# A change to a kernel

A Trainium2 kernel in raw Bass. Each change is traced through the code before it is run; then its result is given, and at the end why.

## The inputs

From the reference program:

~~~python
D_MODEL = 2048
BATCH = 1
SEQ = 256
DEPTH = 1
N_HEADS = 16
QK_NOPE_DIM = 128
QK_ROPE_DIM = 64
QK_HEAD_DIM = QK_NOPE_DIM + QK_ROPE_DIM
V_HEAD_DIM = 128
Q_LORA_RANK = 512
KV_LORA_RANK = 512
ROPE_THETA = 10000.0
Q_BLOCK = 128
POOL_WINDOWS = (2, 4, 8, 16)
POOL_GROUPS = 4
POOL_GROUP_DIM = D_MODEL // 8
POOL_WIDTH = POOL_GROUPS * POOL_GROUP_DIM
N_BRANCHES = 2
D_FF = (8 * D_MODEL + 3 * 256 - 1) // (3 * 256) * 256
EPS = 1e-6
IN_SPLITS = (Q_LORA_RANK, KV_LORA_RANK, QK_ROPE_DIM, POOL_WIDTH, N_BRANCHES * D_MODEL)
D_IN = sum(IN_SPLITS)
CHUNK = 64
SB_HEADS = 8
SB_HEAD_DIM = 128
SB_WIDTH = SB_HEADS * SB_HEAD_DIM
SGU_GROUPS = 8
SGU_GROUP_DIM = 128
SGU_WIDTH = SGU_GROUPS * SGU_GROUP_DIM
SGU_LEN = 128
D_FF_2 = 4 * D_MODEL
IN_COLS = 3 * SB_WIDTH + 2 * SGU_WIDTH + 2 * D_MODEL
_drawn_inputs = setup_inputs
def setup_inputs(seed=0):
    out = dict(first_inputs(seed))
    for name, value in second_inputs(seed + 1).items():
        if name != "x":
            out[name + "_2"] = value
    return out
def setup_inputs(seed=0):
    import zlib
    import numpy as np
    out = dict(_drawn_inputs(seed))
    spreads = {}
    factors = {'attn_norm_g': 4.413,
     'b_gate': 8.0,
     'q_a_norm_g': 8.0,
     'kv_a_norm_g': 8.0,
     'q_norm_g': 8.0,
     'k_norm_g': 8.0,
     'pool_scale': 14.532,
     'ffn_norm_g': 12.816,
     'g_q_2': 200.0,
     'g_k_2': 200.0,
     'sgu_ln_g_2': 38.384,
     'sgu_ln_b_2': 200.0,
     'b_spatial_2': 31.616,
     'g_mix_2': 5.24,
     'g_ff_2': 8.0}
    for name, (base, spread) in spreads.items():
        noise = np.random.default_rng([zlib.crc32(name.encode()), seed]).standard_normal(out[name].shape)
        drawn = base * np.exp(spread * noise) if base else spread * noise
        out[name] = __import__('jax').numpy.asarray(drawn.astype(out[name].dtype))
    for name, factor in factors.items():
        out[name] = (out[name] * factor).astype(out[name].dtype)
    return out
~~~

## The kernel

This version passes the check below. Parts that the changes do not touch are left out, as marked.

~~~python
import numpy as np
import concourse.bass as bass
from concourse import mybir
F32 = mybir.dt.float32
F32R = mybir.dt.float32r
I32 = mybir.dt.int32
ALU = mybir.AluOpType
ACT = mybir.ActivationFunctionType
AX = mybir.AxisListType
P = 128
TOK = 2
S = TOK * P
D = 2048
KC = D // P
N = 512
EPS = 1e-6
Q_RANK, KV_RANK, ROPE, POOL = 512, 512, 64, 1024
NOPE, VDIM, HEADS = 128, 128, 16
QK = NOPE + ROPE
# ... lines 20 to 24 left out
COL_POOL = COL_KR + ROPE
COL_GATE = COL_POOL + POOL
PAIRS = HEADS // 2
# ... lines 28 to 104 left out
    def pair(self, p):
        return (self.panel0 + p) % 2
def two_blocks(nc, x, positions, attn_norm_g, w_in, b_gate, q_a_norm_g, w_q_b, kv_a_norm_g, w_kv_b,
# ... lines 108 to 118 left out
    xres = place("xres", [P, TOK, D])
# ... lines 120 to 140 left out
    k_rope = place("k_rope", [P, 2, S])
# ... lines 142 to 146 left out
    def part(start, *shape):
        size = int(np.prod(shape))
        ap = arena[:, start:start + size]
        if len(shape) == 2:
            return ap.rearrange("p (a b) -> p a b", a=shape[0])
        if len(shape) == 3:
            return ap.rearrange("p (a b c) -> p a b c", a=shape[0], b=shape[1])
        return ap
# ... lines 155 to 160 left out
    q_rows = part(0, TOK, 2, QK)
    k_rows = part(768, TOK, 2, QK)
    v_rows = part(1536, TOK, 2, VDIM)
# ... lines 164 to 175 stand in the diff
    gain_k = part(5312, QK)
    bias = part(5504, N)
# ... lines 178 to 228 left out
    pairs = [nc.alloc_psum_tensor(f"pair{i}", [P, TOK, N], F32) for i in range(2)]
    aux = nc.alloc_psum_tensor("aux", [P, 4, N], F32)
    third = aux[:, 2:4, :]
    tail_bank = [pairs[1][:, 0, :], pairs[1][:, 1, :], aux[:, 0, :]]
    sem = nc.alloc_semaphore
# ... lines 234 to 237 left out
    evac_done = sem("evac_done")
# ... lines 239 to 255 left out
    lhs_hi_ready = sem("lhs_hi_ready")
    lhs_ready = sem("lhs_ready")
# ... lines 258 to 270 left out
    gate_out = sem("gate_out")
    q_sq = sem("q_sq")
# ... lines 273 to 278 stand in the diff
    exp_done = sem("exp_done")
    p_ready = sem("p_ready")
    p_turned = sem("p_turned")
    p_copied = sem("p_copied")
    av_done = sem("av_done")
    av_stored = sem("av_stored")
# ... lines 285 to 290 left out
    moving = sem("moving")
# ... lines 292 to 316 left out
    def token_rows(ap):
        return ap.rearrange("(t p) n -> p t n", p=P)
    block = nc.Block()
    with block:
        @block.sync
        def _(sp):
            def load(at, p, w, col, row0=0, groups=None):
                kch, n = at.panels[p]
                for g in range(kch // 4) if groups is None else groups:
                    k = 2 * g
                    sp.wait_ge(lo_ready, at.gran(p, k) + 2)
                    rows = w[bass.ds(row0 + g * 4 * P, 4 * P), bass.ds(col, n)]
                    sp.dma_start(raw[:, at.raw_slot(p, k), :, 0:n],
                                 rows.rearrange("(c p) n -> p c n", p=P)
                                 ).then_inc(raw_loaded[at.raw_slot(p, k)], 16)
            def move_half(n):
                sp.wait_ge(row_flipped, n + 1)
                r, f, kq = BLOCKS[n - 2]
                sp.wait_ge(lhs_ready, 8 * f + 2 * kq + 2)
# ... lines 336 to 341 left out
            for b in range(4):
                blk = slice(b * N, (b + 1) * N)
                if b == 0:
                    sp.dma_start(xres[:, 0, blk], x[0, 0:P, blk]).then_inc(x_first, 16)
                    sp.dma_start(xres[:, 1, blk], x[0, P:S, blk]).then_inc(x_loaded[0], 16)
                else:
                    sp.dma_start(xres[:, :, blk], token_rows(x[0])[:, :, blk]).then_inc(x_loaded[b], 16)
                if b < 2:
                    rows = w1[b * 4 * P:(b + 1) * 4 * P, COL_POOL:COL_POOL + N].rearrange("(c p) n -> p c n", p=P)
                    sp.dma_start(raw[:, b, 0:2, :], rows[:, 0:2]).then_inc(raw_first[b], 16)
                    sp.dma_start(raw[:, b, 2:4, :], rows[:, 2:4]).then_inc(raw_loaded[b], 16)
                else:
                    load(at, 0, w1, COL_POOL, groups=[b])
            for p, col in enumerate((COL_POOL + N, COL_KR, 0, COL_KV)):
                load(at, p + 1, w1, col)
            with sp.Fori(0, 2) as i:
                for p in range(2):
                    load(At("pool", i), p, w_pool_o[0], i * (2 * N) + p * N)
            def sub(at, p, u):
# ... lines 361 to 378 stand in the diff
            move_half(3)
            load(at, 1, w_out[0], N, groups=[1, 2, 3])
            for p in range(2, 4):
                load(at, p, w_out[0], p * N)
            at = At("ffn_first")
            load(at, 0, w_ffn_gate[0], 0)
# ... lines 385 to 434 left out
            last = At("ffn2_last")
            for j in range(3):
                sp.wait_ge(evac_done, last.panel(5 + j) + 1 + EVAC_CREDIT)
                sp.dma_start(token_rows(out[0])[:, :, j * N:(j + 1) * N],
                             xres[:, :, j * N:(j + 1) * N]).then_inc(out_done, 16)
            for n, (t, c0, c1) in enumerate(TAIL):
                sp.wait_ge(tail_rows, n + 1)
                sp.dma_start(out[0, t * P:(t + 1) * P, c0:c1], xres[:, t, c0:c1]).then_inc(out_done, 16)
            sp.wait_ge(out_done, (3 + len(TAIL)) * 16)
        @block.gpsimd
        def _(pool):
# ... lines 446 to 468 left out
            nc.gpsimd.memset(mix[:, :, D:2 * D], 1.0).then_inc(mix_ones, 1)
            to_all(bias, b_gate[0, 0:N], "bias")
# ... lines 471 to 476 stand in the diff
                    pool.wait_ge(moved_taken, b)
                pool.sem_inc(moving, 1)
# ... lines 479 to 482 left out
            def move_rows(n):
                pool.wait_ge(row_flipped, n + 1)
                if n >= 2:
                    r, f, kq = BLOCKS[n - 2]
                    pool.wait_ge(lhs_ready, 8 * f + 2 * kq + 2)
# ... lines 488 to 519 left out
        def _(act):
            def hi(at, p, k0, k1, after_panel=None):
                for k in range(k0, k1):
                    width = at.panels[p][1] if after_panel is None else after_panel
                    act.wait_ge(raw_loaded[at.raw_slot(p, k)], at.loads(p, k))
                    act.wait_ge(gran_used, at.gran(p, k) + 1)
                    h = (at.gran0 + at.starts[p] + k) % 2
                    nc.scalar.activation(w_hi[:, at.slot(p, k), :, 0:width],
                                         raw[:, at.raw_slot(p, k), 2 * h:2 * h + 2, 0:width],
                                         ACT.Copy).then_inc(hi_ready, 1)
# ... lines 530 to 534 left out
            def squares_of(b, at=None, p=None):
                if at is not None:
                    act.wait_ge(evac_done, at.panel(p) + 1 + EVAC_CREDIT)
# ... lines 538 to 541 left out
                if b == 3:
                    act.sem_inc(sumsq, 1)
# ... lines 544 to 548 left out
            def first_half(b):
                act.wait_ge(raw_first[b], 16)
                act.wait_ge(gran_used, at.gran(0, 2 * b) + 1)
                nc.scalar.activation(w_hi[:, at.slot(0, 2 * b), :, :], raw[:, b, 0:2, :],
                                     ACT.Copy).then_inc(hi_ready, 1)
            def scaled_pieces(kq):
                for p in (2 * kq, 2 * kq + 1):
                    t = p % 2
                    act.wait_ge(scaled, p + 1)
                    nc.scalar.activation(lhs_hi[:, 4 * kq:4 * kq + 4, t * P:(t + 1) * P],
                                         mix[:, t, kq * N:(kq + 1) * N].rearrange("p (c t) -> p c t", c=4),
                                         ACT.Copy).then_inc(lhs_hi_ready, 1)
            def moved_block(n, kq, free):
                act.wait_ge(row_moved[n % 2], pool_moves(n))
                if HALVED[n]:
                    act.wait_ge(half_moved[n % 2], sp_moves(n))
                act.wait_ge(gran_used, free)
                nc.scalar.activation(hid_rows(lhs_hi, 4 * kq), turn_t[n % 2].rearrange("p a n i -> p n a i"),
                                     ACT.Copy).then_inc(lhs_hi_ready, 2)
            def refill(kq):
                nc.scalar.activation(lhs_hi[:, 4 * kq:4 * kq + 4, :], act_t[:, 4 * kq:4 * kq + 4, :],
                                     ACT.Copy).then_inc(lhs_hi_ready, 1)
# ... lines 571 to 582 left out
            act.sem_inc(gran_used, SPLIT)
# ... lines 584 to 607 left out
            def low_squares(p):
# ... lines 609 to 613 left out
                act.sem_inc(sumsq, 1)
            for p in range(2, 5):
                hi(at, p, 0, 4)
                if p == 4:
# ... lines 618 to 622 left out
                    act.sem_inc(kr_sq, 1)
# ... lines 624 to 636 left out
            nxt = At("pool")
# ... lines 638 to 649 left out
            def moved_low():
                act.wait_ge(low_moved, 512)
                for b in range(2):
                    nc.scalar.activation(hid_rows(low_hi, 4 * b), low_t[b].rearrange("p a n i -> p n a i"),
                                         ACT.Copy).then_inc(low_hi_ready, 2)
# ... lines 655 to 664 stand in the diff
                act.drain().then_inc(qk_copied, 1)
            def attend_c(u):
                act.wait_ge(max_ready, u)
                for h in range(2):
                    for t in range(TOK):
                        c = slice(0, P) if t == 0 else slice(P, 3 * P)
                        nc.scalar.activation(probs[:, h, c], probs[:, h, c], ACT.Exp,
                                             bias=row_max[:, 2 * t + h:2 * t + h + 1],
                                             accum_out=row_sum[:, 2 * t + h:2 * t + h + 1])
                act.drain().then_inc(exp_done, 1)
            def attend_d(u):
                act.wait_ge(p_turned, u)
                nc.scalar.activation(p_t, aux[:, 2:4, 0:384], ACT.Copy).then_inc(p_copied, 1)
            def attend_e(u):
                act.wait_ge(av_done, u)
                nc.scalar.activation(act_t[:, bass.ds(u * 2 - 2, 2), :],
                                     aux[:, 0, :].rearrange("p (h t) -> p h t", h=2), ACT.Copy
                                     ).then_inc(av_stored, 1)
            def rows_q(at, p, u):
# ... lines 684 to 726 stand in the diff
                for s in range(2):
                    sub(At("heads", i), 3 * s, i * 2 + (1 + s), True)
            sub(At("heads_last"), 0, PAIRS - 1, True, True)
# ... lines 730 to 736 stand in the diff
            attend_d(PAIRS)
            hi(at, 0, 12, 14)
            attend_e(PAIRS)
            act.drain()
            refill(3)
# ... lines 742 to 744 left out
            at, nxt = At("out"), At("ffn_first")
# ... lines 746 to 752 left out
            def hid_turn(b, c0=0, first=0):
                act.wait_ge(moved, (b + first) * 256 + 256)
                nc.scalar.activation(hid_rows(low_hi, c0), turn_out.rearrange("p a n i -> p n a i"),
                                     ACT.Copy).then_inc(hid_hi_ready, 1)
# ... lines 757 to 762 left out
            act.sem_inc(hid_ready, 1)
# ... lines 764 to 785 left out
            at, nxt = At("ffn_last"), At("in2")
# ... lines 787 to 813 left out
            def qk_moved(b):
                act.wait_ge(moved, 256 * (T_QK + b + 1))
                nc.scalar.activation(hid_rows(qk_t, 4 * b), turn_out.rearrange("p a n i -> p n a i"),
                                     ACT.Copy).then_inc(moved_taken, 1)
# ... lines 818 to 820 left out
            for p in range(1, 10):
# ... lines 822 to 835 left out
                elif p <= 8:
# ... lines 837 to 841 left out
                    if p == 6:
                        act.wait_ge(moved, 256 * (T_WS + 1))
                        nc.scalar.activation(ws_t.rearrange("p g (a i) -> p g a i", a=4),
                                             turn_out.rearrange("p a n i -> p n a i"),
                                             ACT.Copy).then_inc(moved_taken, 1)
# ... lines 847 to 914 left out
            at, nxt = At("out2"), At("ffn2_first")
# ... lines 916 to 944 left out
        def _(dve):
            v = nc.vector
            def lo(at, p, k0, k1, width=None):
                for k in range(k0, k1):
                    n = at.panels[p][1] if width is None else width
                    h = (at.gran0 + at.starts[p] + k) % 2
                    dve.wait_ge(hi_ready, at.gran(p, k) + 1)
                    v.tensor_tensor(w_lo[:, at.slot(p, k), :, 0:n],
                                    raw[:, at.raw_slot(p, k), 2 * h:2 * h + 2, 0:n],
                                    w_hi[:, at.slot(p, k), :, 0:n].bitcast(F32),
                                    ALU.subtract).then_inc(lo_ready, 1)
# ... lines 956 to 975 left out
            def refill(n_hi, kq):
                dve.wait_ge(lhs_hi_ready, n_hi + kq + 1)
                c = slice(4 * kq, 4 * kq + 4)
                v.tensor_tensor(lhs_lo[:, c, :], act_t[:, c, :], lhs_hi[:, c, :].bitcast(F32),
                                ALU.subtract).then_inc(lhs_ready, 2)
# ... lines 981 to 989 left out
            def moved_block(n_hi, n, kq):
                dve.wait_ge(lhs_hi_ready, n_hi + 2 * kq + 2)
                v.tensor_tensor(hid_rows(lhs_lo, 4 * kq), turn_t[n % 2].rearrange("p a n i -> p n a i"),
                                hid_rows(lhs_hi, 4 * kq).bitcast(F32), ALU.subtract).then_inc(lhs_ready, 2)
# ... lines 994 to 1054 left out
            dve.sem_inc(lo_ready, LO_CREDIT)
            dve.sem_inc(evac_done, EVAC_CREDIT)
# ... lines 1057 to 1060 left out
            for b in range(4):
# ... lines 1062 to 1067 left out
                for p in (2 * b, 2 * b + 1):
                    t = p % 2
                    dve.wait_ge(lhs_hi_ready, p + 1)
                    v.tensor_tensor(lhs_lo[:, 4 * b:4 * b + 4, t * P:(t + 1) * P],
                                    mix[:, t, b * N:(b + 1) * N].rearrange("p (c t) -> p c t", c=4),
                                    lhs_hi[:, 4 * b:4 * b + 4, t * P:(t + 1) * P].bitcast(F32),
                                    ALU.subtract).then_inc(lhs_ready, 1)
# ... lines 1075 to 1082 left out
            def low_norm(p, n_sums, n_roots, gains, rows):
# ... lines 1084 to 1090 left out
                dve.drain().then_inc(evac_done, 1)
            for p in range(1, 5):
# ... lines 1093 to 1095 left out
                if p <= 2:
# ... lines 1097 to 1101 left out
                    dve.drain().then_inc(evac_done, 1)
                if p == 2:
                    rope_tables()
                if p == 4:
# ... lines 1106 to 1110 left out
                    dve.drain().then_inc(evac_done, 1)
# ... lines 1112 to 1119 left out
            nxt = At("pool")
# ... lines 1121 to 1128 left out
            for b, rows in enumerate((cq_rows, ckv_rows)):
                v.transpose(low_x[b].rearrange("p f n i -> p n f i"),
                            rows.rearrange("p t (c d) -> p c t d", c=4)).then_inc(low_flipped, 1)
            with dve.Fori(0, 2) as i:
                at = At("pool", i)
                for p in range(2):
                    lo(at, p, 4, 8)
                    panel_done(at, p)
                    v.tensor_copy(mix[:, :, bass.ds(i * (2 * N) + p * N, N)], pairs[at.pair(p)][:]
                                  ).then_inc(evac_done, 1)
# ... lines 1139 to 1142 left out
                                    hid_rows(low_hi, 4 * b).bitcast(F32), ALU.subtract).then_inc(low_ready, 2)
                dve.drain()
# ... lines 1145 to 1157 stand in the diff
                                per_head(inv, 4, ROPE), ALU.mult)
# ... lines 1159 to 1166 stand in the diff
                dve.drain()
                v.tensor_reduce(row_max[:, 0:2], probs[:, :, 0:P], AX.X, ALU.max)
# ... lines 1169 to 1174 stand in the diff
                v.tensor_tensor(probs[:, :, 0:P], probs[:, :, 0:P],
                                row_inv[:, 0:2].unsqueeze(2).broadcast_to([P, 2, P]), ALU.mult)
                v.tensor_tensor(probs[:, :, P:3 * P], probs[:, :, P:3 * P],
                                row_inv[:, 2:4].unsqueeze(2).broadcast_to([P, 2, 2 * P]), ALU.mult)
                dve.drain().then_inc(p_ready, 1)
            def sub(at, p, u, has_last, last=False):
                if has_last:
                    attend_a(u)
                    attend_b(u)
                lo(at, p, 4, 8)
# ... lines 1185 to 1193 stand in the diff
                    v.scalar_tensor_tensor(gate_tmp[:, t, :], pairs[at.pair(p)][:, t, :], x_inv[:, t:t + 1],
                                           bias, ALU.mult, ALU.add)
# ... lines 1196 to 1204 stand in the diff
                qp = pairs[at.pair(p + 1)][:, :, 0:2 * QK].rearrange("p t (h d) -> p t h d", h=2)
                v.tensor_tensor(q_rows, qp, gain_q.unsqueeze(1).unsqueeze(1).broadcast_to([P, TOK, 2, QK]),
                                ALU.mult)
# ... lines 1208 to 1213 stand in the diff
                v.tensor_tensor(m, m, gate_tmp, ALU.mult)
                dve.wait_ge(kv_sq, u + 1)
                v.tensor_reduce(ss[:, 4:8].rearrange("p (t h) -> p t h", t=TOK), squares[:, :, :, 0:NOPE],
                                AX.X, ALU.add)
                kp = pairs[at.pair(p + 2)][:].rearrange("p t (h d) -> p t h d", h=2)[:, :, :, 0:NOPE]
# ... lines 1219 to 1225 stand in the diff
            sub(At("heads_first"), 0, 0, False)
            dve.wait_ge(mix_ones, 1)
            with dve.Fori(0, (PAIRS - 2) // 2) as i:
# ... lines 1229 to 1231 left out
            def add_branch(pair, col):
# ... lines 1233 to 1235 left out
                dve.drain().then_inc(evac_done, 1)
                v.tensor_tensor(m, m, a, ALU.add)
                dve.drain()
            def add_x(at, p, col, pair=None):
                panel_done(at, p)
                xs = xres[:, :, col:col + N]
                ps = pairs[at.pair(p) if pair is None else pair][:]
# ... lines 1243 to 1251 stand in the diff
            dve.wait_ge(av_stored, PAIRS)
            refill(8, 3)
            dve.sem_inc(side_go, 1)
# ... lines 1255 to 1267 left out
                panel_done(at, 5)
                add_branch(at.pair(5), 3 * N)
# ... lines 1270 to 1275 stand in the diff
                flip_rows(n)
                for p in range(1, 3):
# ... lines 1278 to 1286 left out
            def hid_turn(b, c0=0):
                dve.wait_ge(hid_hi_ready, b + 1)
                v.tensor_tensor(hid_rows(low_lo, c0), turn_out.rearrange("p a n i -> p n a i"),
                                hid_rows(low_hi, c0).bitcast(F32), ALU.subtract).then_inc(moved_taken, 1)
# ... lines 1291 to 1296 left out
            def silu_gate(at, p, b):
# ... lines 1298 to 1301 left out
                dve.drain().then_inc(evac_done, 1)
            def times_up(at, p, b):
# ... lines 1304 to 1307 left out
                dve.drain().then_inc(evac_done, 1)
                dve.sem_inc(hid_ready, 1)
                flip(b, by_chunk(hid))
            dve.drain()
            dve.sem_inc(side_go, 1)
# ... lines 1313 to 1336 left out
            at, nxt = At("ffn_last"), At("in2")
            block(at, NB1 - 2, True)
            dve.wait_ge(loaded["gain"], 32)
# ... lines 1340 to 1353 stand in the diff
            at = At("in2")
            dve.drain()
            dve.sem_inc(side_go, 1)
# ... lines 1357 to 1359 left out
            def qk_norm(p):
# ... lines 1361 to 1369 left out
                rows = qk_rows.rearrange("p t (h d) -> p t h d", h=4)
# ... lines 1371 to 1373 left out
                dve.drain().then_inc(evac_done, 1)
# ... lines 1375 to 1378 left out
            def panel_taken(n):
                dve.wait_ge(gelu_done, n)
                dve.sem_inc(evac_done, 1)
# ... lines 1382 to 1430 left out
            def head2(at, p, head, last=False):
# ... lines 1432 to 1460 left out
                dve.wait_ge(gate_out, head + PAIRS + 1)
                dve.sem_inc(evac_done, 1)
# ... lines 1463 to 1468 left out
            dve.wait_ge(av_stored, 2 * PAIRS)
            def mix_turn(at, i):
# ... lines 1471 to 1473 left out
                dve.drain().then_inc(evac_done, 1)
            dve.sem_inc(side_go, 1)
# ... lines 1476 to 1497 left out
            def relu_square(at, b, src):
# ... lines 1499 to 1502 left out
                dve.drain().then_inc(evac_done, 1)
                dve.sem_inc(hid_ready, 1)
# ... lines 1505 to 1527 left out
            for n, (t, c0, c1) in enumerate(TAIL):
                dve.wait_ge(tail_mm, n + 1)
                v.tensor_tensor(xres[:, t, c0:c1], xres[:, t, c0:c1], tail_bank[n][:, 0:c1 - c0], ALU.add)
# ... lines 1531 to 1537 stand in the diff
                parts = [(c, t, c0 + 2 * k + c, slice(t * P, (t + 1) * P)) for c in range(2) for t in range(TOK)]
                pe.wait_ge(hi_ready, at.gran(p, k) + 1)
# ... lines 1540 to 1545 stand in the diff
                for c, t, ch, tok in parts:
                    mm = nc.tensor.matmul(ps[:, t, 0:n], hi_t[:, ch, tok], w_lo[:, s, c, 0:n], start=False,
                                          stop=stop and 2 * k + c == kch - 1)
                mm.then_inc(gran_used, 1)
            def bank_free(at, p):
                pe.wait_ge(evac_done, at.panel(p) - 1 + EVAC_CREDIT)
            def gemm(at, p, left, c0=0, groups=None, ps=None, start=True, stop=True):
                ps = pairs[at.pair(p)] if ps is None else ps
                kch = at.panels[p][0]
                groups = range(kch // 4) if groups is None else groups
                if groups[0] == 0:
                    bank_free(at, p)
                for g in groups:
                    granule(at, p, 2 * g, left, c0, ps, start, stop)
                    granule(at, p, 2 * g + 1, left, c0, ps, start, stop)
# ... lines 1561 to 1570 stand in the diff
                        pe.wait_ge(x_first, 16)
                    else:
# ... lines 1573 to 1590 left out
            def first_granule(k):
                s = at.slot(0, k)
                ps = pairs[at.pair(0)]
                parts = [(c, t, 2 * k + c, slice(t * P, (t + 1) * P)) for t in range(TOK) for c in range(2)]
                pe.wait_ge(hi_ready, at.gran(0, k) + 1)
                for c, t, ch, tok in parts:
                    if c == 0:
                        pe.wait_ge(lhs_hi_ready, k // 2 * 2 + t + 1)
                    nc.tensor.matmul(ps[:, t, :], lhs_hi[:, ch, tok], w_hi[:, s, c, :], start=ch == 0, stop=False)
                for c, t, ch, tok in parts:
                    if c == 0:
                        pe.wait_ge(lhs_ready, k // 2 * 2 + t + 1)
                    nc.tensor.matmul(ps[:, t, :], lhs_lo[:, ch, tok], w_hi[:, s, c, :], start=False, stop=False)
                pe.wait_ge(lo_ready, at.gran(0, k) + 1 + LO_CREDIT)
                for c, t, ch, tok in parts:
                    mm = nc.tensor.matmul(ps[:, t, :], lhs_hi[:, ch, tok], w_lo[:, s, c, :], start=False,
                                          stop=ch == KC - 1)
                mm.then_inc(gran_used, 1)
# ... lines 1609 to 1618 left out
            for k in range(KC // 2):
                pe.wait_ge(lo_ready, at.gran(2, k) + 1 + LO_CREDIT)
                s = at.slot(2, k)
                for c in range(2):
# ... lines 1623 to 1625 left out
                    mm = nc.tensor.matmul(dst, w_hi[:, s, c, 0:P], lhs_lo[:, ch, :], start=False,
                                          stop=ch == KC - 1)
                mm.then_inc(gran_used, 1)
# ... lines 1629 to 1635 left out
            pe.wait_ge(evac_done, 2 + EVAC_CREDIT)
            pe.wait_ge(loaded["pool"], 32)
            for c in range(8):
# ... lines 1639 to 1641 left out
                mm = nc.tensor.matmul(dst[:, P:S], u_rows[:, 1, ch], pool_a[:, c // 2, S:S + P],
                                      start=False, stop=True)
                if c % 2:
                    mm.then_inc(pool_mm, 1)
            gemm(at, 4, wide)
            pe.wait_ge(pool_out, 1)
            for j in range(8):
                dst = aux[:, j // 2, (j % 2) * S:(j % 2 + 1) * S]
                g, d = j // 2, j % 2
                for c in range(2):
                    mm = nc.tensor.matmul(dst, w_grp[:, g, c, d * P:(d + 1) * P], act_t[:, 2 * g + c, :],
                                          start=c == 0, stop=c == 1)
                if j % 2:
                    mm.then_inc(pool_mm, 1)
            with pe.Fori(0, 2) as i:
                for p in range(2):
# ... lines 1658 to 1665 stand in the diff
                        turn(aux[:, 0, c], q_rows[:, t, h, 0:NOPE])
                        turn(aux[:, 1, c], k_rows[:, t, h, 0:NOPE])
                    c = slice(t * P, (t + 1) * P)
# ... lines 1669 to 1682 stand in the diff
                pe.wait_ge(p_ready, u)
                for h in range(2):
# ... lines 1685 to 1687 left out
            def values(u):
                pe.wait_ge(p_copied, u)
                for h in range(2):
                    dst = aux[:, 0, h * S:(h + 1) * S]
                    nc.tensor.matmul(dst, v_rows[:, 0, h, :], p_t[:, h, 0:S], start=True, stop=False)
                    mm = nc.tensor.matmul(dst[:, P:S], v_rows[:, 1, h, :], p_t[:, h, S:S + P],
# ... lines 1694 to 1716 stand in the diff
                    sub(At("heads", i), 3 * s, i * 2 + (1 + s), True)
            sub(At("heads_last"), 0, PAIRS - 1, True)
            at = At("attn_o")
            pe.wait_ge(lhs_ready, 10)
            gemm(at, 0, wide, groups=[0], stop=False)
            pe.wait_ge(lhs_ready, 12)
# ... lines 1723 to 1733 stand in the diff
            granule(at, 1, 3, wide, 0, pairs[at.pair(1)], stop=False)
            values(PAIRS)
            granule(at, 1, 4, wide, 0, pairs[at.pair(1)], stop=False)
            granule(at, 1, 5, wide, 0, pairs[at.pair(1)], stop=False)
            pe.wait_ge(lhs_ready, 16)
            for p in range(2):
                gemm(at, 2 + p, wide, KC - 4, start=False)
# ... lines 1741 to 1751 stand in the diff
                gemm(at, 1, wide)
                pe.wait_ge(moved_taken, i + 1)
                for j in range(4):
                    gemm(at, 2 + j, low)
# ... lines 1756 to 1759 left out
            pe.wait_ge(moved_taken, NB1)
# ... lines 1761 to 1767 stand in the diff
                    mm = nc.tensor.matmul(aux[:, g // 2, (g % 2) * S:(g % 2 + 1) * S].rearrange("p (t d) -> p t d", t=TOK),
                                          ws_t[:, g, :], vs[:, :, g * P:(g + 1) * P], start=True, stop=True)
                    if g % 2:
                        mm.then_inc(sgu_mm, 1)
# ... lines 1772 to 1776 left out
            def head2(at, p, head):
# ... lines 1778 to 1794 left out
                nc.tensor.matmul(aux[:, 2, P:S], v_head[:, 1, :], att[:, S:S + P], start=False, stop=True
                                 ).then_inc(av_done, 1)
# ... lines 1797 to 1802 left out
            for g in range(2):
                pe.wait_ge(lhs_ready, 8 * 5 + 2 * g + 2)
                gemm(at, 0, wide, 0, [g])
            for g in range(2):
                pe.wait_ge(lhs_ready, 8 * 5 + 2 * g + 6)
                gemm(at, 1, wide, 8, [g])
            with pe.Fori(1, 3) as i:
                gemm(At("mix2", i), 0, wide)
                gemm(At("mix2", i), 1, wide, 8)
            at = At("mix2", 3)
# ... lines 1813 to 1823 stand in the diff
                for j in range(4):
                    gemm(at, 1 + j, low, ps=pairs[j % 2])
# ... lines 1826 to 1834 left out
            for n, (t, c0, c1) in enumerate(TAIL):
                tok, cs = slice(t * P, (t + 1) * P), slice(c0 - 3 * N, c1 - 3 * N)
                for ch in range(4):
                    s, c = at.slot(8, ch // 2), ch % 2
                    ps = tail_bank[n][:, 0:c1 - c0]
                    nc.tensor.matmul(ps, low_hi[:, 4 + ch, tok], w_hi[:, s, c, cs], start=ch == 0, stop=False)
                    nc.tensor.matmul(ps, low_hi[:, 4 + ch, tok], w_lo[:, s, c, cs], start=False, stop=False)
                    mm = nc.tensor.matmul(ps, low_lo[:, 4 + ch, tok], w_hi[:, s, c, cs], start=False, stop=ch == 3)
                mm.then_inc(tail_mm, 1)
# ... lines 1844 to 1863 left out
        lo = np.maximum(dst + 1 - w, 0)
# ... lines 1865 to 1882 left out
~~~

## The check

Each version is built for the chip and then run in the instruction-level simulator with its race detector on. The run must end, and the outputs must be finite and agree with the reference within bounds. A version can fail by a data race, a semaphore race, a deadlock, NaN or inf, wrong values, a read of memory that it has not written, or a refusal by the build. The simulator fills memory that was never written with NaN and refuses most reads of bytes that still belong to an earlier tile.

## Change 1, to the kernel above

~~~diff
--- before.py
+++ after.py
@@ -164,12 +164,15 @@
     q_tn = part(2048, 2, S)
     k_tn = part(2560, 2, S)
     p_t = part(2048, 2, 384)
-    q_rope = part(3072, S)
+    q_rope = part(2560, S)
+    last_q_rope = part(3072, S)
+    qk_x = xres[:, 0, 0:1536].rearrange("p (f n i) -> p f n i", f=4, n=12)
+    qk_m = xres[:, 1, 0:1536].rearrange("p (a n i) -> p a n i", a=4, n=12)
     k_rope_rows = part(3584, TOK, 2, ROPE)
     q_rope_rows = part(3840, TOK, 2, ROPE)
     gate_tmp = part(3072, TOK, N)
     probs = part(4096, 2, 384)
-    squares = part(4096, TOK, 2, QK)
+    squares = xres[:, 0, 0:TOK * 2 * QK].rearrange("p (t h d) -> p t h d", t=TOK, h=2)
     rope_a = part(4096, TOK, 2, ROPE)
     rope_b = part(4352, TOK, 2, ROPE)
     gain_q = part(5120, QK)
@@ -273,6 +276,11 @@
     kv_sq = sem("kv_sq")
     qk_done = sem("qk_done")
     qk_turned = sem("qk_turned")
+    qk_flipped = sem("qk_flipped")
+    qk_moved_pool = sem("qk_moved_pool")
+    qk_moved_sp = sem("qk_moved_sp")
+    v_taken = sem("v_taken")
+    x_again = sem("x_again")
     qk_copied = sem("qk_copied")
     scored = sem("scored")
     max_ready = sem("max_ready")
@@ -361,18 +369,28 @@
                 load(at, p, w1, u * N + COL_GATE)
                 load(at, p + 1, w_q_b[0], u * (2 * QK))
                 load(at, p + 2, w_kv_b[0], (u * P) * 4)
+            def move_qk(u):
+                sp.wait_ge(qk_flipped, u)
+                for f in range(2, 4):
+                    for a in range(4):
+                        sp.dma_start(qk_m[f * 32:(f + 1) * 32, a], qk_x[a * 32:(a + 1) * 32, f]
+                                     ).then_inc(qk_moved_sp, 16)
             sub(At("heads_first"), 0, 0)
             with sp.Fori(0, (PAIRS - 2) // 2) as i:
                 for s in range(2):
                     sub(At("heads", i), 3 * s, i * 2 + (1 + s))
+                    move_qk(i * 2 + (1 + s))
             sub(At("heads_last"), 0, PAIRS - 1)
+            move_qk(PAIRS - 1)
             at = At("attn_o")
             for p in range(2):
                 load(at, p, w_attn_o[0], p * N)
             for p in range(2):
                 load(at, 2 + p, w_attn_o[0], p * N, (KC - 4) * P)
-            for p in range(2, 4):
-                load(at, 2 + p, w_attn_o[0], p * N)
+            load(at, 4, w_attn_o[0], 2 * N)
+            sp.wait_ge(qk_done, 1)
+            sp.dma_start(xres[:, :, 0:1536], token_rows(x[0])[:, :, 0:1536]).then_inc(x_again, 16)
+            load(at, 5, w_attn_o[0], 3 * N)
             at = At("out")
             load(at, 0, w_out[0], 0)
             load(at, 1, w_out[0], N, groups=[0])
@@ -471,6 +489,12 @@
             with pool.Fori(1, PAIRS) as u:
                 pool.wait_ge(bias_used, u)
                 to_all(bias, b_gate[0, bass.ds(u * N, N)], "bias")
+                pool.wait_ge(qk_flipped, u)
+                pool.sem_inc(moving, 1)
+                for f in range(2):
+                    for a in range(4):
+                        pool.dma_start(qk_m[f * 32:(f + 1) * 32, a], qk_x[a * 32:(a + 1) * 32, f]
+                                       ).then_inc(qk_moved_pool, 16)
             def move(b, first=False, src=turn_in, dst=turn_out):
                 pool.wait_ge(flipped, b + 1)
                 if not first:
@@ -655,10 +679,24 @@
             def attend_a(u):
                 root(u + 2, inv, inv)
             def attend_b(u):
-                act.wait_ge(qk_turned, u)
+                act.wait_ge(qk_moved_pool, u * 128)
+                act.wait_ge(qk_moved_sp, u * 128)
+                def moved_rows(n0, n1):
+                    return qk_m[:, :, n0:n1, :].rearrange("p a n i -> p n a i")
+                nc.scalar.activation(q_tn.rearrange("p h (t a i) -> p (h t) a i", t=TOK, a=4), moved_rows(0, 4),
+                                     ACT.Copy)
+                nc.scalar.activation(q_rope.rearrange("p (t a i) -> p t a i", t=TOK, a=4), moved_rows(8, 10),
+                                     ACT.Copy)
+                for h in range(2):
+                    own = slice(h * ROPE, (h + 1) * ROPE)
+                    nc.scalar.activation(k_rope[own, h, :].rearrange("p (t a i) -> p t a i", t=TOK, a=4),
+                                         qk_m[own, :, 10:12, :].rearrange("p a n i -> p n a i"), ACT.Copy)
+                act.drain().then_inc(qk_copied, 1)
+            def last_b():
+                act.wait_ge(qk_turned, 1)
                 nc.scalar.activation(q_tn, aux[:, 0, :].rearrange("p (h t) -> p h t", h=2), ACT.Copy)
                 nc.scalar.activation(k_tn, aux[:, 1, :].rearrange("p (h t) -> p h t", h=2), ACT.Copy)
-                nc.scalar.activation(q_rope, aux[:, 2, 0:S], ACT.Copy)
+                nc.scalar.activation(last_q_rope, aux[:, 2, 0:S], ACT.Copy)
                 for h in range(2):
                     own = slice(h * ROPE, (h + 1) * ROPE)
                     nc.scalar.activation(k_rope[own, h, :], aux[own, 3, 0:S], ACT.Copy)
@@ -684,43 +722,45 @@
                 panel_done(at, p)
                 nc.scalar.activation(squares, pairs[at.pair(p)][:, :, 0:2 * QK].rearrange(
                     "p t (h d) -> p t h d", h=2), ACT.Square).then_inc(q_sq, 1)
-            def rows_kv(at, p, u):
+            def rows_kv(at, p, u, has_last):
                 panel_done(at, p)
                 kv = pairs[at.pair(p)][:].rearrange("p t (h d) -> p t h d", h=2)
                 act.wait_ge(q_sq, u * 2 + 2)
-                nc.scalar.activation(squares[:, :, :, 0:NOPE], kv[:, :, :, 0:NOPE], ACT.Square)
-                nc.scalar.activation(v_rows, kv[:, :, :, NOPE:NOPE + VDIM], ACT.Copy)
-                act.drain().then_inc(kv_sq, 1)
+                nc.scalar.activation(squares[:, :, :, 0:NOPE], kv[:, :, :, 0:NOPE], ACT.Square).then_inc(kv_sq, 1)
+                if has_last:
+                    act.wait_ge(av_done, u)
+                nc.scalar.activation(v_rows, kv[:, :, :, NOPE:NOPE + VDIM], ACT.Copy).then_inc(v_taken, 1)
             def sub(at, p, u, has_last, last=False):
                 if has_last:
                     attend_a(u)
-                hi(at, p, 4, 6)
-                hi(at, p, 6, 8)
-                if has_last:
-                    attend_b(u)
-                else:
+                hi(at, p, 4, 8)
+                if not has_last:
                     moved_low()
                 hi(at, p + 1, 0, 2)
                 if has_last:
-                    attend_c(u)
+                    attend_b(u)
                 hi(at, p + 2, 0, 2)
-                if has_last:
-                    attend_d(u)
                 if last:
                     panel_done(at, p)
                     refill(0)
                 act.wait_ge(gate_in, u + 1)
                 nc.scalar.activation(gate_tmp, gate_tmp, ACT.Sigmoid).then_inc(gate_out, 1)
+                if has_last:
+                    attend_c(u)
+                hi(at, p + 2, 2, 3, N)
                 rows_q(at, p + 1, u)
+                hi(at, p + 2, 3, 4, N)
+                if has_last:
+                    attend_d(u)
+                if last:
+                    refill(1)
+                hi(at, p + 2, 4, 5, N)
+                rows_kv(at, p + 2, u, has_last)
                 if has_last:
                     attend_e(u)
-                hi(at, p + 2, 2, 4, N)
+                hi(at, p + 2, 5, 6, N)
                 if last:
                     act.drain()
-                    refill(1)
-                rows_kv(at, p + 2, u)
-                hi(at, p + 2, 4, 6, N)
-                if last:
                     refill(2)
             sub(At("heads_first"), 0, 0, False)
             with act.Fori(0, (PAIRS - 2) // 2) as i:
@@ -730,7 +770,7 @@
             at = At("attn_o")
             attend_a(PAIRS)
             hi(at, 0, 4, 8)
-            attend_b(PAIRS)
+            last_b()
             hi(at, 0, 8, 10)
             attend_c(PAIRS)
             hi(at, 0, 10, 12)
@@ -1145,13 +1185,15 @@
             def per_head(scales, first, n):
                 return scales[:, first:first + 4].rearrange("p (t h) -> p t h", t=TOK).unsqueeze(3).broadcast_to(
                     [P, TOK, 2, n])
-            def attend_a(u):
+            def attend_a(u, between=None):
                 v.tensor_tensor(ss[:, 4:8].rearrange("p (t h) -> p t h", t=TOK),
                                 ss[:, 4:8].rearrange("p (t h) -> p t h", t=TOK),
                                 kr_ss.unsqueeze(2).broadcast_to([P, TOK, 2]), ALU.add)
                 dve.drain()
                 inverse_root(u + 2, inv, ss, QK)
                 v.tensor_tensor(q_rows, q_rows, per_head(inv, 0, QK), ALU.mult)
+                if between is not None:
+                    between()
                 v.tensor_tensor(k_rows[:, :, :, 0:NOPE], k_rows[:, :, :, 0:NOPE], per_head(inv, 4, NOPE),
                                 ALU.mult)
                 v.tensor_tensor(k_rope_rows, krr[:].unsqueeze(2).broadcast_to([P, TOK, 2, ROPE]),
@@ -1159,8 +1201,17 @@
                 dve.drain()
             def attend_b(u):
                 rope(q_rope_rows, q_rows[:, :, :, NOPE:QK], rope_a, rope_b, 2)
-                dve.sem_inc(qk_done, 1)
-            def attend_c(u):
+                if u is None:
+                    dve.sem_inc(qk_done, 1)
+                    return
+                for n, rows in ((0, q_rows), (4, k_rows)):
+                    v.transpose(qk_x[:, :, n:n + 4, :].rearrange("p f n i -> p n f i"),
+                                rows[:, :, :, 0:NOPE].rearrange("p t h d -> p h t d"))
+                for n, rows in ((8, q_rope_rows), (10, k_rope_rows)):
+                    v.transpose(qk_x[:, :, n:n + 2, :].rearrange("p f n i -> p n f i"),
+                                rows.rearrange("p t h d -> p t (h d)"))
+                dve.drain().then_inc(qk_flipped, 1)
+            def attend_c(u, between=None):
                 dve.wait_ge(scored, u)
                 v.scalar_tensor_tensor(probs, aux[:, 0:2, 0:384], SM_SCALE,
                                        causal.unsqueeze(1).broadcast_to([P, 2, 384]), ALU.mult, ALU.add)
@@ -1169,6 +1220,8 @@
                 v.tensor_reduce(row_max[:, 2:4], probs[:, :, P:3 * P], AX.X, ALU.max)
                 dve.drain()
                 v.tensor_scalar(row_max, row_max, -1.0, None, ALU.mult).then_inc(max_ready, 1)
+                if between is not None:
+                    between()
                 dve.wait_ge(exp_done, u)
                 v.reciprocal(row_inv, row_sum)
                 dve.drain()
@@ -1185,9 +1238,7 @@
                 if not has_last:
                     moved_low()
                 lo(at, p + 1, 0, 2)
-                if has_last:
-                    attend_c(u)
-                lo(at, p + 2, 0, 2)
+                lo(at, p + 2, 0, 1)
                 panel_done(at, p)
                 dve.wait_ge(loaded["bias"], u * 16 + 16)
                 for t in range(TOK):
@@ -1196,9 +1247,10 @@
                 dve.drain().then_inc(evac_done, 1)
                 dve.sem_inc(gate_in, 1)
                 dve.sem_inc(bias_used, 1)
-                if last:
-                    dve.wait_ge(av_stored, PAIRS - 2)
-                    refill(8, 0)
+                if has_last:
+                    attend_c(u, lambda: lo(at, p + 2, 1, 2))
+                else:
+                    lo(at, p + 2, 1, 2)
                 dve.wait_ge(q_sq, u * 2 + 1)
                 v.tensor_reduce(ss[:, 0:4].rearrange("p (t h) -> p t h", t=TOK), squares, AX.X, ALU.add)
                 dve.drain().then_inc(q_sq, 1)
@@ -1208,6 +1260,8 @@
                 dve.drain().then_inc(evac_done, 1)
                 lo(at, p + 2, 2, 4, N)
                 if last:
+                    dve.wait_ge(av_stored, PAIRS - 2)
+                    refill(8, 0)
                     refill(8, 1)
                 dve.wait_ge(gate_out, u + 1)
                 m = mix[:, :, bass.ds(u * N, N)]
@@ -1219,7 +1273,9 @@
                 v.tensor_tensor(k_rows[:, :, :, 0:NOPE], kp,
                                 gain_k[:, 0:NOPE].unsqueeze(1).unsqueeze(1).broadcast_to([P, TOK, 2, NOPE]),
                                 ALU.mult)
-                dve.drain().then_inc(evac_done, 1)
+                dve.drain()
+                dve.wait_ge(v_taken, u + 1)
+                dve.sem_inc(evac_done, 1)
                 lo(at, p + 2, 4, 6, N)
                 if last:
                     refill(8, 2)
@@ -1243,9 +1299,9 @@
                 v.tensor_tensor(xs, xs, ps, ALU.add)
                 dve.drain().then_inc(evac_done, 1)
             at = At("attn_o")
-            attend_a(PAIRS)
-            attend_b(PAIRS)
-            lo(at, 0, 4, 10)
+            attend_a(PAIRS, lambda: lo(at, 0, 4, 5))
+            attend_b(None)
+            lo(at, 0, 5, 10)
             attend_c(PAIRS)
             lo(at, 0, 10, 14)
             dve.sem_inc(evac_done, 2)
@@ -1270,6 +1326,8 @@
             bridge(12, 0, at, 5, At("out"), last_branch)
             def out_panels(at, nxt, n_hi, n, n_gains):
                 lo(at, 0, 8, 12)
+                if n_gains == 1:
+                    dve.wait_ge(x_again, 16)
                 add_x(at, 0, 0)
                 dve.wait_ge(loaded["gain"], 16 * n_gains)
                 gained(0)
@@ -1340,14 +1398,13 @@
             for j in range(4):
                 lo(at, 6 + j, 4, 5)
                 add_x(at, 6 + j, j * N)
+                if j >= 2:
+                    moved_block(28, 6 + j, j - 2)
                 gained(j)
                 flip_rows(8 + j)
-                if j >= 2:
-                    moved_block(28, 6 + j, j - 2)
                 lo(at, 6 + j, 5, 6)
-            lo(nxt, 0, 4, 5)
             moved_block(28, 10, 2)
-            lo(nxt, 0, 5, 7)
+            lo(nxt, 0, 4, 7)
             moved_block(28, 11, 3)
             lo(nxt, 0, 7, 8)
             dve.sem_inc(qk2_sq, 1)
@@ -1531,7 +1588,7 @@
                 dve.drain().then_inc(tail_rows, 1)
         @block.tensor
         def _(pe):
-            def granule(at, p, k, left, c0, ps, start=True, stop=True):
+            def granule(at, p, k, left, c0, ps, start=True, stop=True, low_part=None):
                 kch, n = at.panels[p]
                 hi_t, lo_t = left
                 s = at.slot(p, k)
@@ -1540,6 +1597,8 @@
                 for c, t, ch, tok in parts:
                     nc.tensor.matmul(ps[:, t, 0:n], hi_t[:, ch, tok], w_hi[:, s, c, 0:n],
                                      start=start and k == 0 and c == 0, stop=False)
+                if low_part is not None:
+                    pe.wait_ge(lhs_ready, low_part)
                 for c, t, ch, tok in parts:
                     nc.tensor.matmul(ps[:, t, 0:n], lo_t[:, ch, tok], w_hi[:, s, c, 0:n], start=False, stop=False)
                 pe.wait_ge(lo_ready, at.gran(p, k) + 1 + LO_CREDIT)
@@ -1561,10 +1620,12 @@
             wide, low = (lhs_hi, lhs_lo), (low_hi, low_lo)
             def turn(dst, src):
                 return nc.tensor.transpose(dst, src, ident[0:src.shape[0], :])
-            def gemm_after(at, f, left, c0=0, ps=None):
+            def gemm_after(at, f, n_hi):
+                bank_free(at, 0)
                 for g in range(4):
-                    pe.wait_ge(lhs_ready, 8 * f + 2 * g + 2)
-                    gemm(at, 0, left, c0, [g], ps)
+                    pe.wait_ge(lhs_hi_ready, n_hi + 2 * g + 2)
+                    granule(at, 0, 2 * g, wide, 0, pairs[at.pair(0)], low_part=8 * f + 2 * g + 2)
+                    granule(at, 0, 2 * g + 1, wide, 0, pairs[at.pair(0)])
             def x_pieces(kq):
                 for p in (2 * kq, 2 * kq + 1):
                     if p == 0:
@@ -1658,8 +1719,8 @@
                     for g in range(2):
                         pe.wait_ge(low_ready, 4 * g + 4)
                         gemm(At("pool", i), p, low, groups=[g])
-            def turn_qk(u):
-                pe.wait_ge(qk_done, u)
+            def turn_qk():
+                pe.wait_ge(qk_done, 1)
                 for t in range(TOK):
                     for h in range(2):
                         c = slice(h * S + t * P, h * S + (t + 1) * P)
@@ -1669,14 +1730,20 @@
                     turn(aux[:, 2, c], q_rope_rows[:, t].rearrange("p h d -> p (h d)"))
                     ins = turn(aux[:, 3, c], k_rope_rows[:, t].rearrange("p h d -> p (h d)"))
                 ins.then_inc(qk_turned, 1)
-            def score(u):
+            def score(u, last=False):
                 pe.wait_ge(qk_copied, u)
                 parts = [(h, t, slice(t * P, (2 * t + 1) * P)) for h in range(2) for t in range(TOK)]
                 for h, t, c in parts:
-                    nc.tensor.matmul(aux[:, h, c], q_tn[:, h, t * P:(t + 1) * P], k_tn[:, h, 0:(t + 1) * P],
-                                     start=t == 0, stop=False)
+                    if last:
+                        nc.tensor.matmul(aux[:, h, c], q_tn[:, h, t * P:(t + 1) * P], k_tn[:, h, 0:(t + 1) * P],
+                                         start=t == 0, stop=False)
+                    else:
+                        nc.tensor.matmul(aux[:, h, c].rearrange("p (n a i) -> p n a i", a=4, i=32),
+                                         q_tn[:, h, t * P:(t + 1) * P],
+                                         qk_m[:, :, 4 + 2 * h:5 + 2 * h + t, :].rearrange("p a n i -> p n a i"),
+                                         start=t == 0, stop=False)
                 for h, t, c in parts:
-                    mm = nc.tensor.matmul(aux[:, h, c], q_rope[:, t * P:(t + 1) * P],
+                    mm = nc.tensor.matmul(aux[:, h, c], (last_q_rope if last else q_rope)[:, t * P:(t + 1) * P],
                                           k_rope[:, h, 0:(t + 1) * P], start=False, stop=t == 1)
                 mm.then_inc(scored, 1)
             def turn_p(u):
@@ -1694,23 +1761,19 @@
                                           start=False, stop=True)
                 mm.then_inc(av_done, 1)
             def sub(at, p, u, has_last):
-                gemm(at, p, wide, groups=[0, 1])
-                if has_last:
-                    turn_qk(u)
-                gemm(at, p, wide, groups=[2])
+                gemm(at, p, wide)
                 if has_last:
                     score(u)
-                gemm(at, p, wide, groups=[3])
-                if not has_last:
+                else:
                     pe.wait_ge(low_ready, 12)
-                bank_free(at, p + 1)
-                granule(at, p + 1, 0, low, 0, pairs[at.pair(p + 1)])
+                gemm(at, p + 1, low)
+                bank_free(at, p + 2)
+                granule(at, p + 2, 0, low, 4, pairs[at.pair(p + 2)])
                 if has_last:
                     turn_p(u)
-                granule(at, p + 1, 1, low, 0, pairs[at.pair(p + 1)])
+                granule(at, p + 2, 1, low, 4, pairs[at.pair(p + 2)])
                 if has_last:
                     values(u)
-                gemm(at, p + 2, low, 4)
             sub(At("heads_first"), 0, 0, False)
             with pe.Fori(0, (PAIRS - 2) // 2) as i:
                 for s in range(2):
@@ -1723,11 +1786,11 @@
             gemm(at, 0, wide, groups=[1], stop=False)
             pe.wait_ge(lhs_ready, 14)
             granule(at, 0, 4, wide, 0, pairs[at.pair(0)], stop=False)
-            turn_qk(PAIRS)
+            turn_qk()
             granule(at, 0, 5, wide, 0, pairs[at.pair(0)], stop=False)
+            score(PAIRS, True)
             bank_free(at, 1)
             granule(at, 1, 0, wide, 0, pairs[at.pair(1)], stop=False)
-            score(PAIRS)
             granule(at, 1, 1, wide, 0, pairs[at.pair(1)], stop=False)
             granule(at, 1, 2, wide, 0, pairs[at.pair(1)], stop=False)
             turn_p(PAIRS)
@@ -1741,11 +1804,11 @@
             gemm(at, 4, wide)
             gemm(at, 5, wide)
             at = At("out")
-            gemm_after(at, 2, wide)
+            gemm_after(at, 2, 12)
             for p in range(1, 4):
                 gemm(at, p, wide)
             at = At("ffn_first")
-            gemm_after(at, 3, wide)
+            gemm_after(at, 3, 20)
             gemm(at, 1, wide)
             def block(at, i, last=False):
                 gemm(at, 0, wide)
@@ -1761,7 +1824,7 @@
             for j in range(4):
                 gemm(at, 6 + j, low, 4)
             at = At("in2")
-            gemm_after(at, 4, wide)
+            gemm_after(at, 4, 28)
             def spatial():
                 pe.wait_ge(ln_done, 1)
                 for g in range(GROUPS):
@@ -1813,11 +1876,11 @@
             for kq in range(4):
                 gemm(at, kq // 2, wide, kq // 2 * 8, [kq % 2])
             at = At("out2")
-            gemm_after(at, 6, wide)
+            gemm_after(at, 6, 40)
             for p in range(1, 4):
                 gemm(at, p, wide)
             at = At("ffn2_first")
-            gemm_after(at, 7, wide)
+            gemm_after(at, 7, 48)
             def block2(at, i, last=False):
                 gemm(at, 0, wide, ps=third)
                 pe.wait_ge(moved_taken, i + (NB1 + T_FF2 + 1))
~~~

### Trace

1. Hunks in order.
- Arena: `q_rope` moves to 2560 and `last_q_rope` takes 3072. `qk_x`, `qk_m` and `squares` are laid over `xres`.
- Semaphores: `qk_flipped`, `qk_moved_pool`, `qk_moved_sp`, `v_taken` and `x_again` are added.
- SP: `move_qk`, and a reload of x before panel 5 of "attn_o".
- Pool: eight DMAs per `u`.
- ACT: `attend_b` reads `qk_m`; `last_b` keeps the PE path; `rows_kv` is split; `sub` is reordered.
- DVE: transposes replace the PE turn; `between` callbacks; `attend_c` moves after the gate; `v_taken` is waited on; `x_again` is waited on; `moved_block` moves earlier in "ffn_last".
- PE: `low_part`, a new `gemm_after`, `score(last)`, and a reordered `sub`.

2. Is the move a correct transpose? The DVE works on 32×32 blocks, so `qk_x[a*32+i', f, n, i]` holds token `a*32+i`, feature `f*32+i'`. The DMA `qk_m[f*32:(f+1)*32, a] <- qk_x[a*32:(a+1)*32, f]` puts it on partition `f*32+i'`. The index n is (h t): 0..3 for q, 4..7 for k, 8..9 for q rope by t, 10..11 for k rope. `moved_rows(0, 4)` goes to `p (h t) a i`, which matches. In `score`, `4 + 2*h : 5 + 2*h + t` gives t+1 blocks, so the width is (t+1)*128, equal to c. Rope partitions are `(h d)`, and `own` takes 64 per head. Values agree. Every operand steps partitions in dim 0 only.

3. DMA counts. Pool issues f=0,1 by a=0..3, so 8 DMAs and 128 per `u`; SP does the same for f=2,3. ACT waits for `u * 128` on each. SP runs u=1 to 6 in the loop (i=0..2, s=0,1) and then 7; Pool runs `Fori(1, PAIRS)`, 1 to 7. Only the full total is waited for; the Trainium skill's DMA page warns that a partial count can pass early where DMAs in flight share a semaphore. `pool.sem_inc(moving, 1)` adds seven counts; no waiter on `moving` is printed, so nothing printed is shifted.

4. Reuse of `qk_x` and `qk_m`. Can the u=2 transposes overwrite `qk_x` while u=1 moves read it? ACT waits for both moves, then gives `qk_copied`; PE `score(1)` follows; DVE `attend_c(1)` waits on `scored`, and only afterwards reaches sub 2. The same chain covers PE's read of `qk_m` against the next DMA, since both queues wait on `qk_flipped`. ACT's `squares` write in `rows_q(u)` lies after its own `attend_b(u)` waits. DVE reads `squares` before its next transposes. For u=0, ACT's `scaled_pieces` waits on `scaled`, which orders PE's use of x before `squares` lands there.

5. x reload. SP waits for `qk_done`, 1, given in `attend_b(None)` after all seven `attend_c` calls, so the last `qk_m` read is past. The loaded columns 0:1536 cover `qk_x`, `qk_m` and `squares`. `out_panels` with `n_gains == 1` waits for `x_again` before `add_x(at, 0, 0)`. Columns 1536 up were never overlaid. SP blocking there could stall weights, but DVE needs only panel 0 granule 4, already loaded, to reach `qk_done`.

6. Arena overlaps. `q_rope` 2560:2816 shares bytes with `p_t` 2048:2816. `attend_d(u)` writes `p_t` after `scored`; `attend_b(u+1)` follows `attend_e(u)`, which waited on `av_done`. `last_q_rope` 3072:3328 lies in `gate_tmp`, whose final DVE read precedes `qk_done`. `rope_a` lies in `probs`: DVE's sub u ends behind `v_taken`, and ACT gives that after `attend_d(u)` waited on `p_turned`. Each overlap has its own chain.

7. Aux banks. `score(u+1)` writes banks 0 and 1; `attend_e(u)` reads bank 0. `qk_copied` of u+1 comes from an ACT drain behind that read. For the last turn, `rows_kv` now precedes `attend_e(7)`, so `v_taken` alone would not order it; but PE waits `lhs_ready` 14, which needs ACT `refill(2)` after `act.drain()`. `values(u)` writes bank 0 only after `p_copied`, past DVE's read.

8. `v_rows` and the kv bank. `values(u)` reads the rows of the pair before; ACT's new copy waits `act.wait_ge(av_done, u)`, which closes that hazard. PE reuse is held by `v_taken` before `evac_done`. One doubt remains: `kv_sq` now fires after the squares alone, so DVE's multiply reading `kp` may run while ACT copies `kv[..., NOPE:]` from the same banks. They are two reads, so no data is disputed between them. The skill's PSUM page says that on silicon ScalarE-read against VectorE-read collides as well. DVE first runs a reduce of 512 elements, which gives ACT time unless it stands on `av_done`. Whether the simulator's detector counts read against read is not shown, so this stays the open risk.

9. Deadlock, trip u=1. ACT does hi p 4..7, p+1 0..1, then `attend_b`, which needs DVE's transposes at the head of DVE's sub, and the SP move. SP's move stands behind this sub's loads. PE does all of panel p without attention, then `score`. DVE `lo(p+2, 0, 1)` needs the hi that ACT gives after `attend_b`; no cycle. `attend_c` on DVE waits on `scored`, then calls `lo(p+2, 1, 2)`, whose hi was issued before the sigmoid. PE `turn_p` needs `p_ready`, which needs ACT's exp, placed before `rows_q`. `values` needs `attend_d`, behind `rows_q` and so behind panel p+1, already multiplied. `rows_kv` needs granule 1 of p+2, issued before `values`. DVE's `v_taken` needs `av_done`, which DVE no longer holds up. `SPLIT` and the raw depth are left out; only modest depth is needed.

10. Last pair. `qk_copied` counts 7 plus one from `last_b`, so `score(PAIRS, True)` at 8 is met. `qk_turned` and `qk_done` count 1 each. `lo(at, 0, 4, 5)` inside `attend_a` serves granule 4 before `turn_qk()`; granule 5 is served by `lo(at, 0, 5, 10)`. `hi(at, 0, 8, 10)` follows `last_b` and frees DVE.

11. `gemm_after`. `lhs_hi_ready` is 8 + 4 = 12 before "out", then 20 and 28, plus 8 and 4 for 40, then 48. The waits `n_hi + 2g + 2` match moved blocks that add 2. `low_part` equals the old `8f + 2g + 2`. In "ffn_last", `moved_block` before `gained(j)` follows the drain of `add_x` that gives `evac_done`; ACT's lines there are left out, and no printed line makes ACT wait on `gained(j)` first.

12. Weighing. Values, counts and orders close. The riskiest new access is the overlay on `xres`, closed by `act.wait_ge(qk_moved_sp, u * 128)` and by `dve.wait_ge(x_again, 16)`. The leftover doubt is the read against read on the kv banks of step 8, possible only on some schedules. The forecast is a pass, with a bank conflict next in likelihood.

Verdict before the run: it passes the check (chance of passing: 72 in 100).

### Result

The version failed with a data race.

~~~text
PsumBankConflict: PSUM bank conflict (core 0): DVE READ(pair1) and the earlier Activation READ(pair1) both use PSUM bank 2, partitions 0-31, and nothing orders them: the earlier instruction is Activation instruction #119 and engine DVE is only synchronized with Activation instructions through #118.
Prior Instruction I-1911 : ACT Activation out=[dt.float32@arena_70_set+1536:[[6144, 128], [1, 512]]] in=[dt.float32@pair1_set+128:[[1024, 128], [256, 4], [1, 128]], 0, 1, 0] func=ActivationFunctionType.Copy  update:S[v_taken]++1
Current Instruction I-4236 : DVE TensorTensor out=[dt.float32@arena_70_set+768:[[6144, 128], [192, 4], [1, 128]]] in=[dt.float32@pair1_set:[[1024, 128], [256, 4], [1, 128]], dt.float32@arena_70_set+5312:[[6144, 128], [0, 2], [0, 2], [1, 128]]] op=AluOpType.mult 
~~~

## Trying a fix

Step 8 found it: Activation #119 is the `v_rows` copy from `pair1_set+128`, `update:S[v_taken]++1`; the DVE multiply into `k_rows` (+768) reads `pair1_set`, synchronized only through #118, the square giving `kv_sq`. The existing `v_taken` wait must precede that multiply, leaving `kv_sq` early for the reduce.

~~~diff
--- before.py
+++ after.py
@@ -1271,10 +1271,9 @@
                                 AX.X, ALU.add)
                 kp = pairs[at.pair(p + 2)][:].rearrange("p t (h d) -> p t h d", h=2)[:, :, :, 0:NOPE]
+                dve.wait_ge(v_taken, u + 1)
                 v.tensor_tensor(k_rows[:, :, :, 0:NOPE], kp,
                                 gain_k[:, 0:NOPE].unsqueeze(1).unsqueeze(1).broadcast_to([P, TOK, 2, NOPE]),
                                 ALU.mult)
-                dve.drain()
-                dve.wait_ge(v_taken, u + 1)
-                dve.sem_inc(evac_done, 1)
+                dve.drain().then_inc(evac_done, 1)
                 lo(at, p + 2, 4, 6, N)
                 if last:
~~~

The wait puts the ACT copy before the DVE read of the same banks, and `evac_done` still follows both reads. No count changes. ACT needs `av_done` for the copy, and `values(u)` depends on `p_ready`, `attend_d` and two granules whose DVE work all lies earlier, so no cycle arises. The remaining risk is a fault elsewhere in the overlays or the reordered tail, hidden until now by this stop. Chance of passing: 83 in 100.

The patched version passed the check.

The pass confirms that the moved wait removes the reported conflict and that no cycle or further fault showed behind it in the check; the patched version was not run on a chip. It is a cure: `v_taken` now orders the two bank reads. It gives up starting the `k_rows` multiply while ACT still waits on `av_done`, and keeps `kv_sq` early for the reduce and the rest of the change.

## Why change 1 failed

The deciding rule is in the Trainium skill's PSUM page and in the check's message: accesses of two engines to one bank and quadrant with nothing to order them conflict, reads against reads included. Before the change, `act.drain().then_inc(kv_sq, 1)` stood behind both ACT reads, so DVE's `dve.wait_ge(kv_sq, u + 1)` covered the copy too.

If the accesses overlap on a chip, the page gives `PSUM_COLLISION`, status 1004, and mostly wrong data for colliding readers. Whether they overlap in a given run is a matter of timing.

The trace in hindsight. Step 8 found the very pair and then let it go. It said "They are two reads, so no data is disputed between them" and left open whether the detector counts read against read, though the PSUM page it cited names ScalarE-read with VectorE-read as a measured collision. It also leaned on the reduce giving ACT time; duration orders nothing, and the step itself noted that ACT may stand on `av_done`. Step 12 then wrote "Values, counts and orders close", which was false while this hazard was open, and called it "possible only on some schedules"; the order is missing on every trip of `sub`.

Step 4's overlay argument and step 5's account of SP were not contradicted by the runs. Step 6 says `rope_a` is protected through `v_taken`; that wait stands in the patched version too, merely earlier, so the chain survives the repair.

To carry over. When a semaphore increment moves from a drain after several ACT reads of a PSUM bank to the first of them, check that each DVE access to the same bank and quadrant, reads included, is still ordered against every one of those ACT reads, not merely that the bank's release is.
